# Ordering and signalling at the end of each trip of the GpSimd overflow-pair loop in the expert stage

A Trainium2 kernel in raw Bass, reviewed for correctness before it was run.

## The reference

~~~python
import math
import jax, jax.numpy as jnp
from jax import lax
import numpy as np
D_MODEL = 1024
BATCH = 1
SEQ = 512
DEPTH = 2
DEC_BATCH = 1
DEC_SEQ = 64
PAST_LEN = 128
CHUNK = 64
N_PAR_LAYERS = (DEPTH + 1) // 2
N_GM_LAYERS = DEPTH // 2
POOL_WINDOWS = (2, 4, 8, 16)
POOL_GROUPS = 4
POOL_GROUP_DIM = D_MODEL // 8
POOL_WIDTH = POOL_GROUPS * POOL_GROUP_DIM
POOL_STATE = max(POOL_WINDOWS) - 1
N_HEADS = 8
HEAD_DIM = D_MODEL // 16
N_KV_HEADS = 4
Q_PER_KV = N_HEADS // N_KV_HEADS
ATT_WIDTH = N_HEADS * HEAD_DIM
N_IDX_HEADS = 8
IDX_DIM = 64
TOPK_MAX = 256
Q_BLOCK = 128
ROPE_THETA = 500000.0
MIX_WIDTH = POOL_WIDTH + ATT_WIDTH
GM_CHUNK = 128
GM_HALF = D_MODEL
GM_GROUPS = 8
GM_GROUP_DIM = GM_HALF // GM_GROUPS
N_EXPERT_GROUPS = 4
EXPERTS_PER_GROUP = 8
N_EXPERTS = N_EXPERT_GROUPS * EXPERTS_PER_GROUP
TOPK_IN_GROUP = 2
D_EXPERT = D_MODEL // 4
MOE_BLOCK = 128
RMS_EPS = 1e-6
LN_EPS = 1e-5
kernel_name = "hybrid_pool_dsa_gmlp_hmoe_stream_step"
def rmsnorm(x, g):
    xf = x.astype(jnp.float32)
    y = xf * lax.rsqrt(jnp.mean(xf * xf, axis=-1, keepdims=True) + RMS_EPS)
    return (y * g.astype(jnp.float32)).astype(x.dtype)
def layernorm(x, g, b):
    xf = x.astype(jnp.float32)
    mu = jnp.mean(xf, axis=-1, keepdims=True)
    var = jnp.mean(jnp.square(xf - mu), axis=-1, keepdims=True)
    y = (xf - mu) * lax.rsqrt(var + LN_EPS)
    return (y * g.astype(jnp.float32) + b.astype(jnp.float32)).astype(x.dtype)
def partial_rope(x, pos):
    rd = x.shape[-1] // 4
    half = rd // 2
    inv = 1.0 / (ROPE_THETA ** (jnp.arange(half, dtype=jnp.float32) / half))
    ang = pos.astype(jnp.float32)[:, None] * inv[None, :]
    cos = jnp.cos(ang)[None, :, None, :]
    sin = jnp.sin(ang)[None, :, None, :]
    xr = x[..., :rd].astype(jnp.float32)
    x1, x2 = xr[..., :half], xr[..., half:]
    rot = jnp.concatenate([x1 * cos - x2 * sin, x2 * cos + x1 * sin], axis=-1).astype(x.dtype)
    return jnp.concatenate([rot, x[..., rd:]], axis=-1)
def pool_mixer(xp, hist, pos, w_grp, scale):
    B, T, _ = xp.shape
    full = jnp.concatenate([hist, xp], axis=1)
    cs = jnp.cumsum(full.astype(jnp.float32), axis=1)
    cs = jnp.concatenate([jnp.zeros((B, 1, POOL_WIDTH), jnp.float32), cs], axis=1)
    means = []
    for gi, w in enumerate(POOL_WINDOWS):
        sl = slice(gi * POOL_GROUP_DIM, (gi + 1) * POOL_GROUP_DIM)
        s = cs[:, POOL_STATE + 1:POOL_STATE + 1 + T, sl] - cs[:, POOL_STATE + 1 - w:POOL_STATE + 1 - w + T, sl]
        cnt = jnp.minimum(pos + 1, w).astype(jnp.float32)[None, :, None]
        means.append(s / cnt)
    mean = jnp.concatenate(means, axis=-1)
    d = (mean - xp.astype(jnp.float32)).astype(xp.dtype).reshape(B, T, POOL_GROUPS, POOL_GROUP_DIM)
    y = jnp.einsum('btgc,gcd->btgd', d, w_grp).reshape(B, T, POOL_WIDTH) * scale
    return y, full[:, -POOL_STATE:]
def dsa_block(q, qi, wi, q_pos, k_all, v_all, ki_all):
    B, Tq = q.shape[:2]
    L = k_all.shape[1]
    n_sel = min(TOPK_MAX, L // 4)
    limit = (q_pos // CHUNK + 1) * CHUNK
    admissible = jnp.arange(L)[None, :] < limit[:, None]
    sc = jnp.einsum('bthd,bsd->bths', qi, ki_all, preferred_element_type=jnp.float32)
    index = jnp.einsum('bths,bth->bts', jax.nn.relu(sc), wi.astype(jnp.float32))
    index = jnp.where(admissible[None], index, -jnp.inf)
    _, top_idx = lax.top_k(index, n_sel)
    sel_ok = top_idx < limit[None, :, None]
    k_sel = jax.vmap(lambda kb, ib: kb[ib])(k_all, top_idx)
    v_sel = jax.vmap(lambda vb, ib: vb[ib])(v_all, top_idx)
    qg = q.reshape(B, Tq, N_KV_HEADS, Q_PER_KV, HEAD_DIM)
    s = jnp.einsum('btkgd,btjkd->btkgj', qg, k_sel, preferred_element_type=jnp.float32) * (HEAD_DIM ** -0.5)
    s = jnp.where(sel_ok[:, :, None, None, :], s, -1e30)
    p = jax.nn.softmax(s, axis=-1)
    o = jnp.einsum('btkgj,btjkd->btkgd', p, v_sel.astype(jnp.float32))
    return o.reshape(B, Tq, ATT_WIDTH).astype(q.dtype)
def dsa_mixer(q, qi, wi, pos, k_all, v_all, ki_all):
    B, T = q.shape[:2]
    if T % Q_BLOCK != 0:
        return dsa_block(q, qi, wi, pos, k_all, v_all, ki_all)
    nb = T // Q_BLOCK
    def to_blocks(a):
        return jnp.swapaxes(a.reshape((B, nb, Q_BLOCK) + a.shape[2:]), 0, 1)
    def one_block(args):
        qb, qib, wib, pb = args
        return dsa_block(qb, qib, wib, pb, k_all, v_all, ki_all)
    o = lax.map(one_block, (to_blocks(q), to_blocks(qi), to_blocks(wi), pos.reshape(nb, Q_BLOCK)))
    return jnp.swapaxes(o, 0, 1).reshape(B, T, ATT_WIDTH)
def parallel_mixer(h, pos, pool_hist, past_k, past_v, past_ki, w_in, pool_w, pool_scale, w_out):
    B, T, _ = h.shape
    proj = jnp.einsum('btd,de->bte', h, w_in)
    sizes = (POOL_WIDTH, N_HEADS * HEAD_DIM, N_KV_HEADS * HEAD_DIM, N_KV_HEADS * HEAD_DIM,
             N_IDX_HEADS * IDX_DIM, IDX_DIM, N_IDX_HEADS)
    cuts = [sum(sizes[:i + 1]) for i in range(len(sizes) - 1)]
    xp, q, k, v, qi, ki, wi = jnp.split(proj, cuts, axis=-1)
    q = partial_rope(q.reshape(B, T, N_HEADS, HEAD_DIM), pos)
    k = partial_rope(k.reshape(B, T, N_KV_HEADS, HEAD_DIM), pos)
    v = v.reshape(B, T, N_KV_HEADS, HEAD_DIM)
    qi = partial_rope(qi.reshape(B, T, N_IDX_HEADS, IDX_DIM), pos)
    ki = partial_rope(ki[:, :, None, :], pos)[:, :, 0, :]
    y_pool, new_hist = pool_mixer(xp, pool_hist, pos, pool_w, pool_scale)
    if past_k is None:
        k_all, v_all, ki_all = k, v, ki
    else:
        k_all = jnp.concatenate([past_k, k], axis=1)
        v_all = jnp.concatenate([past_v, v], axis=1)
        ki_all = jnp.concatenate([past_ki, ki], axis=1)
    y_att = dsa_mixer(q, qi, wi, pos, k_all, v_all, ki_all)
    y = jnp.einsum('btc,cd->btd', jnp.concatenate([y_pool, y_att], axis=-1), w_out)
    return y, k, v, ki, new_hist
def gmlp_mixer(h, w_in, ln_g, ln_b, ws, bs, w_out):
    B, T, _ = h.shape
    z = jax.nn.gelu(jnp.einsum('btd,de->bte', h, w_in))
    u, v = z[..., :GM_HALF], z[..., GM_HALF:]
    v = layernorm(v, ln_g, ln_b)
    if T % GM_CHUNK == 0:
        n, c = T // GM_CHUNK, GM_CHUNK
    else:
        n, c = 1, T
    mask = jnp.tril(jnp.ones((c, c), dtype=bool))
    wsm = jnp.where(mask[None], ws[:, :c, :c], jnp.zeros((), ws.dtype))
    vg = v.reshape(B, n, c, GM_GROUPS, GM_GROUP_DIM)
    mixed = jnp.einsum('gts,bnsgd->bntgd', wsm, vg) + jnp.transpose(bs[:, :c])[None, None, :, :, None]
    gated = u * mixed.reshape(B, T, GM_HALF)
    return jnp.einsum('btc,cd->btd', gated, w_out), v
def routed_experts(xt, expert_id, gates, w_gate, w_up, w_down):
    N, D = xt.shape
    A = N * TOPK_IN_GROUP
    flat_e = expert_id.reshape(-1).astype(jnp.int32)
    flat_tok = jnp.arange(A, dtype=jnp.int32) // TOPK_IN_GROUP
    order = jnp.argsort(flat_e)
    e_sorted = flat_e[order]
    tok_sorted = flat_tok[order]
    gate_sorted = gates.reshape(-1)[order]
    counts = jnp.bincount(flat_e, length=N_EXPERTS)
    padded = (counts + MOE_BLOCK - 1) // MOE_BLOCK * MOE_BLOCK
    pad_end = jnp.cumsum(padded)
    pad_start = pad_end - padded
    start = jnp.cumsum(counts) - counts
    dest = pad_start[e_sorted] + jnp.arange(A, dtype=jnp.int32) - start[e_sorted]
    n_blocks = -(-A // MOE_BLOCK) + N_EXPERTS
    n_rows = n_blocks * MOE_BLOCK
    row_tok = jnp.full((n_rows,), N, dtype=jnp.int32).at[dest].set(tok_sorted)
    x_rows = jnp.concatenate([xt, jnp.zeros((1, D), xt.dtype)], axis=0)[row_tok]
    block_start = jnp.arange(n_blocks, dtype=jnp.int32) * MOE_BLOCK
    block_e = jnp.minimum(jnp.searchsorted(pad_end, block_start, side='right'), N_EXPERTS - 1)
    def expert_block(args):
        xb, e = args
        return (jax.nn.silu(xb @ w_gate[e]) * (xb @ w_up[e])) @ w_down[e]
    y_rows = lax.map(expert_block, (x_rows.reshape(n_blocks, MOE_BLOCK, D), block_e)).reshape(n_rows, D)
    y_assign = y_rows[dest] * gate_sorted[:, None].astype(y_rows.dtype)
    return jnp.zeros_like(xt).at[tok_sorted].add(y_assign)
def hier_moe(h, w_rg, w_re, w_gate, w_up, w_down):
    B, T, D = h.shape
    xt = h.reshape(B * T, D)
    N = xt.shape[0]
    lg = jnp.einsum('nd,dg->ng', xt, w_rg, preferred_element_type=jnp.float32)
    g_sel = jnp.argmax(lg, axis=-1)
    p_grp = jnp.take_along_axis(jax.nn.softmax(lg, axis=-1), g_sel[:, None], axis=-1)[:, 0]
    le = jnp.einsum('nd,de->ne', xt, w_re, preferred_element_type=jnp.float32)
    le = le.reshape(N, N_EXPERT_GROUPS, EXPERTS_PER_GROUP)
    le_g = jnp.take_along_axis(le, g_sel[:, None, None], axis=1)[:, 0]
    top_v, top_j = lax.top_k(le_g, TOPK_IN_GROUP)
    gates = p_grp[:, None] * jax.nn.softmax(top_v, axis=-1)
    expert_id = g_sel[:, None].astype(jnp.int32) * EXPERTS_PER_GROUP + top_j.astype(jnp.int32)
    return routed_experts(xt, expert_id, gates, w_gate, w_up, w_down).reshape(B, T, D)
def setup_inputs(seed: int = 0) -> dict:
    key = jax.random.key(seed)
    ks = jax.random.split(key, 24)
    f32 = jnp.float32
    in_width = (POOL_WIDTH + N_HEADS * HEAD_DIM + 2 * N_KV_HEADS * HEAD_DIM
                + N_IDX_HEADS * IDX_DIM + IDX_DIM + N_IDX_HEADS)
    def nrm(k, shape, scale):
        return jax.random.normal(k, shape, f32) * scale
    return {
        "x_prompt": nrm(ks[0], (BATCH, SEQ, D_MODEL), 1.0),
        "x_sample": nrm(ks[1], (DEC_BATCH, DEC_SEQ, D_MODEL), 1.0),
        "cache_k": nrm(ks[2], (N_PAR_LAYERS, DEC_BATCH, PAST_LEN, N_KV_HEADS, HEAD_DIM), 1.0),
        "cache_v": nrm(ks[3], (N_PAR_LAYERS, DEC_BATCH, PAST_LEN, N_KV_HEADS, HEAD_DIM), 1.0),
        "cache_idx_k": nrm(ks[4], (N_PAR_LAYERS, DEC_BATCH, PAST_LEN, IDX_DIM), 1.0),
        "state_pool": nrm(ks[5], (N_PAR_LAYERS, DEC_BATCH, POOL_STATE, POOL_WIDTH), 1.0),
        "norm_mix": 1.0 + nrm(ks[6], (DEPTH, D_MODEL), 0.05),
        "norm_ffn": 1.0 + nrm(ks[7], (DEPTH, D_MODEL), 0.05),
        "norm_final": 1.0 + nrm(ks[8], (D_MODEL,), 0.05),
        "par_w_in": nrm(ks[9], (N_PAR_LAYERS, D_MODEL, in_width), D_MODEL ** -0.5),
        "par_pool_w": nrm(ks[10], (N_PAR_LAYERS, POOL_GROUPS, POOL_GROUP_DIM, POOL_GROUP_DIM), POOL_GROUP_DIM ** -0.5),
        "par_pool_scale": 1.0 + nrm(ks[11], (N_PAR_LAYERS, POOL_WIDTH), 0.1),
        "par_w_out": nrm(ks[12], (N_PAR_LAYERS, MIX_WIDTH, D_MODEL), MIX_WIDTH ** -0.5),
        "gm_w_in": nrm(ks[13], (N_GM_LAYERS, D_MODEL, 2 * GM_HALF), D_MODEL ** -0.5),
        "gm_ln_g": 1.0 + nrm(ks[14], (N_GM_LAYERS, GM_HALF), 0.05),
        "gm_ln_b": nrm(ks[15], (N_GM_LAYERS, GM_HALF), 0.02),
        "gm_ws": nrm(ks[16], (N_GM_LAYERS, GM_GROUPS, GM_CHUNK, GM_CHUNK), GM_CHUNK ** -0.5),
        "gm_bs": 1.0 + nrm(ks[17], (N_GM_LAYERS, GM_GROUPS, GM_CHUNK), 0.1),
        "gm_w_out": nrm(ks[18], (N_GM_LAYERS, GM_HALF, D_MODEL), GM_HALF ** -0.5),
        "moe_router_group": nrm(ks[19], (DEPTH, D_MODEL, N_EXPERT_GROUPS), D_MODEL ** -0.5),
        "moe_router_expert": nrm(ks[20], (DEPTH, D_MODEL, N_EXPERTS), D_MODEL ** -0.5),
        "moe_w_gate": nrm(ks[21], (DEPTH, N_EXPERTS, D_MODEL, D_EXPERT), D_MODEL ** -0.5),
        "moe_w_up": nrm(ks[22], (DEPTH, N_EXPERTS, D_MODEL, D_EXPERT), D_MODEL ** -0.5),
        "moe_w_down": nrm(ks[23], (DEPTH, N_EXPERTS, D_EXPERT, D_MODEL), D_EXPERT ** -0.5),
    }
def reference(x_prompt, x_sample, cache_k, cache_v, cache_idx_k, state_pool,
              norm_mix, norm_ffn, norm_final,
              par_w_in, par_pool_w, par_pool_scale, par_w_out,
              gm_w_in, gm_ln_g, gm_ln_b, gm_ws, gm_bs, gm_w_out,
              moe_router_group, moe_router_expert, moe_w_gate, moe_w_up, moe_w_down):
    Bp, Tp, _ = x_prompt.shape
    Bs, Ts, _ = x_sample.shape
    past_len = cache_k.shape[2]
    pos_p = jnp.arange(Tp, dtype=jnp.int32)
    pos_s = past_len + jnp.arange(Ts, dtype=jnp.int32)
    xp, xs = x_prompt, x_sample
    kp_l, vp_l, kip_l, poolp_l = [], [], [], []
    ks_l, vs_l, kis_l, pools_l, gmv_l = [], [], [], [], []
    for layer in range(DEPTH):
        j = layer // 2
        hp = rmsnorm(xp, norm_mix[layer])
        hs = rmsnorm(xs, norm_mix[layer])
        if layer % 2 == 0:
            zero_hist = jnp.zeros((Bp, POOL_STATE, POOL_WIDTH), hp.dtype)
            yp, kp, vp, kip, poolp = parallel_mixer(hp, pos_p, zero_hist, None, None, None,
                                                    par_w_in[j], par_pool_w[j], par_pool_scale[j], par_w_out[j])
            ys, ks_, vs_, kis, pools = parallel_mixer(hs, pos_s, state_pool[j], cache_k[j], cache_v[j], cache_idx_k[j],
                                                      par_w_in[j], par_pool_w[j], par_pool_scale[j], par_w_out[j])
            kp_l.append(kp); vp_l.append(vp); kip_l.append(kip); poolp_l.append(poolp)
            ks_l.append(ks_); vs_l.append(vs_); kis_l.append(kis); pools_l.append(pools)
        else:
            yp, _ = gmlp_mixer(hp, gm_w_in[j], gm_ln_g[j], gm_ln_b[j], gm_ws[j], gm_bs[j], gm_w_out[j])
            ys, gv = gmlp_mixer(hs, gm_w_in[j], gm_ln_g[j], gm_ln_b[j], gm_ws[j], gm_bs[j], gm_w_out[j])
            gmv_l.append(gv)
        xp = xp + yp
        xs = xs + ys
        xp = xp + hier_moe(rmsnorm(xp, norm_ffn[layer]), moe_router_group[layer], moe_router_expert[layer],
                           moe_w_gate[layer], moe_w_up[layer], moe_w_down[layer])
        xs = xs + hier_moe(rmsnorm(xs, norm_ffn[layer]), moe_router_group[layer], moe_router_expert[layer],
                           moe_w_gate[layer], moe_w_up[layer], moe_w_down[layer])
    y_prompt = rmsnorm(xp, norm_final)
    y_sample = rmsnorm(xs, norm_final)
    return (y_prompt, y_sample,
            jnp.stack(kp_l), jnp.stack(vp_l), jnp.stack(kip_l), jnp.stack(poolp_l),
            jnp.stack(ks_l), jnp.stack(vs_l), jnp.stack(kis_l), jnp.stack(pools_l),
            jnp.stack(gmv_l))
_drawn_inputs = setup_inputs
def setup_inputs(seed=0):
    import zlib
    import numpy as np
    out = dict(_drawn_inputs(seed))
    spreads = {}
    factors = {'gm_ln_b': 2.868}
    for name, (base, spread) in spreads.items():
        noise = np.random.default_rng([zlib.crc32(name.encode()), seed]).standard_normal(out[name].shape)
        drawn = base * np.exp(spread * noise) if base else spread * noise
        out[name] = __import__('jax').numpy.asarray(drawn.astype(out[name].dtype))
    for name, factor in factors.items():
        out[name] = (out[name] * factor).astype(out[name].dtype)
    return out
~~~

## The kernel before

This version passed the check below.

Parts that the change does not touch are left out, as marked.

~~~python
from contextlib import ExitStack
import numpy as np
import concourse.bass as bass
from concourse import mybir
F32 = mybir.dt.float32
F32R = mybir.dt.float32r
BF16 = mybir.dt.bfloat16
I32 = mybir.dt.int32
U32 = mybir.dt.uint32
ALU = mybir.AluOpType
ACT = mybir.ActivationFunctionType
AX = mybir.AxisListType
P = 128
D = 1024
C = D // P
TP, TS = 512, 64
T = TP + TS
PAST = 128
ROWS = [P] * (TP // P) + [TS]
T0 = [P * j for j in range(len(ROWS))]
NT = len(ROWS)
PW_ = 512
NG = 4
HIST = 15
NH, NKV, HD = 8, 4, 64
NIH = 8
QKV = 1608
QC = QKV // 4
OQ, OK_, OV, OQI, OKI, OWI = 0, 512, 768, 1024, 1536, 1600
NE, EG, NGRP = 32, 8, 4
FE = 256
BLK = 64
PAIRS = NE * BLK // P
MAIN = NE * BLK
NOV = 18
NPB = PAIRS + NOV // 2 + 1
OOB = 1 << 15
TK_P, TK_S = 128, 48
NEG_ADM = -3.0e38
NEG_SEL = -3.4e38
NEG = -1.0e30
FAR = 1.0e30
LINE = HIST + TP + HIST + TS
XP0, XS0 = HIST, HIST + TP + HIST
HALF = T // 2
SCALE = HD ** -0.5
CON = {}
# ... lines 48 to 53 left out
NCON = _at
# ... lines 55 to 82 left out
def build(nc, a, out):
    es = ExitStack()
    with es:
        sb = lambda name, shape, dt=F32: es.enter_context(nc.sbuf_tensor(name, shape, dt))
        sem = lambda name: es.enter_context(nc.semaphore(name))
        ps = [es.enter_context(nc.psum_tensor(f"bank{i}", [P, 512], F32)) for i in range(8)]
        dram = lambda name, shape, dt=F32: nc.dram_tensor(name, shape, dt, kind="Internal").ap()
# ... lines 90 to 108 left out
        eps = sb("eps", [P, 3])
        cell = sb("cell", [1, 6])
        tab = sb("tab", [P, NPB, 2], I32)
        m8 = sb("m8", [P, 8])
# ... lines 113 to 137 left out
        R = cut(ring, NT * QKV).rearrange("p (j n) -> p j n", j=NT)
# ... lines 139 to 257 left out
        HALF_PAIRS = PAIRS // 2
        s_cl = [sem(f"y_loaded{j}") for j in range(NT)]
        s_cry, o_cry, o_fr = ([sem(f"{n}{l}") for l in L2] for n in ("carried", "ov_carried", "ov_rows_out"))
        o_wgu, o_wd, o_xg, o_t, o_te, o_gu = ([sem(f"ov_{n}{l}") for l in L2] for n in
                                              ("gate_up_loaded", "down_loaded", "gathered", "turned", "xT", "gate_up"))
        o_sg, o_h, o_ht, o_hte, o_d, o_y, o_sc = ([sem(f"ov_{n}{l}") for l in L2] for n in
                                                  ("silu", "hidden", "hid_turned", "hiddenT", "down", "y", "scattered"))
        IDX_TILES = [1, 2, 3, 4]
# ... lines 266 to 274 left out
        UNIT = {t: n for n, t in enumerate(t for t in tasks if t[0] not in ("turn", "index"))}
        NPRE = len(UNIT)
# ... lines 277 to 282 left out
        NU = NT * NH
# ... lines 284 to 404 left out
                dst = out[o][0, 0] if o == 4 else out[o][0, 0].rearrange("t h d -> t (h d)")
                sp.dma_start(dst.rearrange("(j p) n -> p j n", p=P), R[:, 0:4, lo:lo + w]).then_inc(s_kvo, 16)
                dst = out[o + 4][0, 0] if o == 4 else out[o + 4][0, 0].rearrange("t h d -> t (h d)")
                sp.dma_start(dst, R[0:TS, 4, lo:lo + w]).then_inc(s_kvo, 16)
            store_rows(1, 0, range(0, 3))
            sp.wait_ge(s_pv, NU)
            downs(0, 2, wdn[1], s_wd[0][1])
            store_rows(1, 0, range(3, 4))
            sp.wait_ge(s_ops, 2 * NT)
            sp.wait_ge(s_kvo, 16 * 6)
            downs(0, 0, wdn[0], s_wd[0][0])
            gate_ups(0, 2, wgu[1], s_wgu[0][1], (0,))
            store_rows(1, 0, range(4, NT))
            gate_ups(0, 2, wgu[1], s_wgu[0][1], (1,))
            third_pair(0, 1)
            store_gates(0)
            for b in range(2):
                sp.wait_ge(s_xg[0][b], 16)
            third_pair(0, 0)
            load_gain(2)
            experts(0)
            sp.wait_ge(s_moe[0], 1)
            for b in range(2):
                sp.dma_start(*((lng, a["gm_ln_g"][0].partition_broadcast(P)) if b else
                               (lnb, a["gm_ln_b"][0].partition_broadcast(P)))).then_inc(s_gml, 16)
            sp.dma_start(wsr, a["gm_ws"][0].rearrange("g t s -> t g s")).then_inc(s_gml, 16)
            load_router(1)
            load_gain(3)
            dense(9)
            sp.wait_ge(s_res, 15)
            downs(1, 0, wdn[0], s_wd[1][0])
            dense(10)
            sp.wait_ge(s_ln, NT)
            sp.dma_start(out[10][0, 0], v[0:TS, 4, :]).then_inc(s_gvo, 16)
            dense(11)
            dense(12)
            sp.wait_ge(s_gt, NT)
            sp.wait_ge(s_gu, 2 * NT)
            downs(1, 2, wdn[1], s_wd[1][1])
            third_pair(1, 1)
            store_rows(3, 1, range(0, 3))
            sp.wait_ge(s_dwf, 13)
            gate_ups(1, 0, wgu[0], s_wgu[1][0])
            store_rows(3, 1, range(3, NT))
            gate_ups(1, 2, wgu[1], s_wgu[1][1], (0,))
            third_pair(1, 0)
            store_gates(1)
            for b in range(2):
                sp.wait_ge(s_xg[1][b], 16)
            gate_ups(1, 2, wgu[1], s_wgu[1][1], (1,))
            downs(1, 4, wdn[2], s_wd[1][2])
            load_gain(4)
            experts(1)
            for j in range(NT):
                sp.wait_ge(s_h, 4 * NT + j + 1)
                dst = out[0][0, T0[j]:T0[j] + P, :] if j < 4 else out[1][0]
                sp.dma_start(dst, row(4, j)[0:ROWS[j], :]).then_inc(s_hst[j % 2], 16)
            sp.wait_ge(s_hst[0], 16 * 9)
            sp.wait_ge(s_hst[1], 16 * 6)
            sp.wait_ge(s_gvo, 16)
            sp.wait_ge(s_poo, 16 * 2)
        @block.gpsimd
        def _(pool):
            done = [0]
            def link(ins):
                done[0] += 1
                ins.then_inc(s_pc, 1)
                pool.wait_ge(s_pc, done[0])
            pool.memset(eps[:, 0:1], 1e-6).then_inc(s_eps, 1)
            pool.memset(eps[:, 1:2], 1e-5).then_inc(s_eps, 1)
            link(pool.memset(cell[:, :], 0.0))
            pool.memset(line[:, :, 0:HIST], 0.0).then_inc(s_pz, 1)
            link(pool.memset(gp[:, :, :], 0.0))
            link(pool.memset(index[:, 0, 0:P], 0.0))
            pool.memset(index[0:64, 0, 64:P], FAR).then_inc(s_m0, 1)
            pool.wait_ge(s_pev, UNIT["pool", 7] + 1)
            pool.wait_ge(s_pz, 1)
            pool.wait_ge(s_te, 1)
            for g in range(NG):
                src, w = line[:, g, :], 1
                for i in range(g + 1):
                    dst = (ta, tb)[i % 2]
                    w *= 2
                    link(pool.tensor_tensor(dst[:, w - 1:LINE], src[:, w - 1:LINE], src[:, w - 1 - w // 2:LINE - w // 2], ALU.add))
                    src = dst
                dst = (ta, tb)[(g + 1) % 2]
                pool.tensor_tensor(dst[:, XP0:XP0 + 16], src[:, XP0:XP0 + 16], c_("rcnt", NG)[:, g, :], ALU.mult)
                link(pool.tensor_scalar(dst[:, XP0 + 16:LINE], src[:, XP0 + 16:LINE], 1.0 / w, None, ALU.mult))
                pool.tensor_tensor(dT[:, g, 0:TP], dst[:, XP0:XP0 + TP], line[:, g, XP0:XP0 + TP], ALU.subtract)
                link(pool.tensor_tensor(dT[:, g, TP:T], dst[:, XS0:LINE], line[:, g, XS0:LINE], ALU.subtract))
                pool.nop().then_inc(s_dt, 1)
            def carry(signal, to, before):
                pool.wait_ge(signal, before)
                pool.tensor_tensor(cell[:, to:to + 1], cell[:, 4:5], cell[:, 5:6], ALU.add).then_inc(signal, 1)
            def take_index(dst, l, i, n):
                pool.tensor_copy(dst, tab[:, bass.ds(i, 1), :].rearrange("p a v -> p (a v)")).then_inc(s_cry[l], 1)
                carry(s_cry[l], 2 * l, 2 * n + 1)
            def gather(l, i, b, n, turned=None, signal=None):
                if turned is not None:
                    pool.wait_ge(s_xt, turned + PAIRS * l)
                take_index(gix[:, b, :], l, i, n)
                pool.indirect_dma_start(xg[:, b, :], None, h_rows[l], bass.IndirectOffsetOnAxis(ap=gix[:, b, 0:1], axis=0),
                                        bounds_check=T - 1, oob_is_err=False).then_inc(signal or s_xg[l][b], 16)
            def gate_index(l, i, b):
                pool.tensor_copy(pix[:, b, :], tab[:, bass.ds(i, 1), :].rearrange("p a v -> p (a v)")).then_inc(s_gcr[l], 1)
                carry(s_gcr[l], 2 * l, 2 * i + 1)
            def gather_gates(l, b, signal, at):
                pool.indirect_dma_start(gp[:, b, :], None, gate_rows[l], bass.IndirectOffsetOnAxis(ap=at[:, b, 1:2], axis=0),
                                        bounds_check=2 * T - 1, oob_is_err=False).then_inc(signal, 16)
            def scatter(l, i, b, n):
                pool.wait_ge(s_yea, i + 1 + PAIRS * l)
                pool.wait_ge(s_yed, i + 1 + PAIRS * l)
                take_index(six[:, b, :], l, i, n)
                pool.indirect_dma_start(y_rows[l], bass.IndirectOffsetOnAxis(ap=six[:, b, 1:2], axis=0), yb[:, b, :], None,
                                        bounds_check=2 * T - 1, oob_is_err=False).then_inc(s_sc[l][b], 16)
            def weights_low(q):
                for k in range(2):
                    pool.wait_ge(s_hi, 2 * (q - 7) + k + 1)
                    part = dw[:, q % 2, 4 * k:4 * k + 4, :]
                    pool.tensor_tensor(dwl[:, q % 2, 4 * k:4 * k + 4, :], part, high[q - 7][:, 4 * k:4 * k + 4, :].bitcast(F32),
                                       ALU.subtract).then_inc(s_lo, 1)
            def hT_low(j, written, before):
                pool.wait_ge(written, before + j + 1)
                cols = slice(T0[j], T0[j] + ROWS[j])
                pool.tensor_tensor(hTl[:, :, cols], hTf[:, :, cols], hTh[:, :, cols].bitcast(F32), ALU.subtract).then_inc(s_hl, 1)
            for l in range(2):
                pool.wait_ge(s_tabc, l + 1)
                for b in range(2):
                    pool.wait_ge(s_hst[b], 16 * ((3 - b) * (l + 1)))
                pool.wait_ge(s_tp, NT * (2 * l + 2))
                gather(l, 0, 0, 0)
                gather(l, 1, 1, 1)
                pool.wait_ge(s_gst, 32 * (l + 1))
                for b in range(2):
                    gate_index(l, b, b)
                    gather_gates(l, b, s_gp[b], pix)
                def step(i, b):
                    gather(l, i + 2, b, 2 * i + 2, i + 1)
                    scatter(l, i, b, 2 * i + 3)
                    gate_index(l, i + 2, b)
                    gather_gates(l, b, s_gp[b], pix)
                with pool.Fori(0, PAIRS // 2 - 1) as r:
                    step(2 * r, 0)
                    step(2 * r + 1, 1)
                gather(l, PAIRS, 0, 2 * PAIRS - 2, PAIRS - 1, o_xg[l])
                scatter(l, PAIRS - 2, 0, 2 * PAIRS - 1)
                gate_index(l, PAIRS, 0)
                gather_gates(l, 0, o_gp[l], pix)
                scatter(l, PAIRS - 1, 1, 2 * PAIRS)
                pool.wait_ge(s_ovf, l + 1)
                npairs = pool.value_load(ovf[0:1, NOV + 1:NOV + 2], min_val=0, max_val=NOV // 2)
                with pool.If(npairs > 0):
                    pool.tensor_tensor(cell[:, 2 * l + 1:2 * l + 2], cell[:, 4:5], cell[:, 5:6], ALU.add).then_inc(o_cry[l], 1)
                    pool.wait_ge(s_sc[l][0], 16 * PAIRS // 2)
                    pool.nop().then_inc(o_fr[l], 1)
                    with pool.Fori(0, npairs) as m:
                        pool.wait_ge(o_t[l], m + 1)
                        carry(o_cry[l], 2 * l + 1, 7 * m + 1)
                        pool.tensor_copy(gix[:, 0, :], tab[:, bass.ds(m + PAIRS + 1, 1), :].rearrange("p a v -> p (a v)")).then_inc(o_cry[l], 1)
                        carry(o_cry[l], 2 * l + 1, 7 * m + 3)
                        pool.indirect_dma_start(xg[:, 0, :], None, h_rows[l], bass.IndirectOffsetOnAxis(ap=gix[:, 0, 0:1], axis=0),
                                                bounds_check=T - 1, oob_is_err=False).then_inc(o_xg[l], 16)
                        pool.wait_ge(o_y[l], 2 * m + 2)
                        carry(o_cry[l], 2 * l + 1, 7 * m + 4)
                        pool.tensor_copy(six[:, 0, :], tab[:, bass.ds(m + PAIRS, 1), :].rearrange("p a v -> p (a v)")).then_inc(o_cry[l], 1)
                        carry(o_cry[l], 2 * l + 1, 7 * m + 6)
                        pool.indirect_dma_start(y_rows[l], bass.IndirectOffsetOnAxis(ap=six[:, 0, 1:2], axis=0), yb[:, 0, :], None,
                                                bounds_check=2 * T - 1, oob_is_err=False).then_inc(o_sc[l], 16)
                        pool.wait_ge(o_sc[l], 16 * m + 16)
                        pool.wait_ge(o_xg[l], 16 * m + 32)
                        gather_gates(l, 0, o_gp[l], gix)
                        pool.wait_ge(o_gp[l], 16 * m + 32)
                        carry(o_cry[l], 2 * l + 1, 7 * m + 7)
                        pool.nop().then_inc(o_fr[l], 1)
                with pool.Else():
                    pass
                for b in range(2):
                    pool.wait_ge(s_sc[l][b], 16 * PAIRS // 2)
                pool.wait_ge(o_xg[l], 16)
                pool.wait_ge(o_gp[l], 16)
                pool.nop().then_inc(s_moe[l], 1)
                def add_rows(j, k):
                    src = y_rows[l][2 * T0[j]:2 * (T0[j] + ROWS[j]), :].rearrange("(p k) n -> p k n", k=2)[:, k, :]
                    pool.dma_start(x[0:ROWS[j], j, :], src, accum_op=ALU.add).then_inc(s_cl[j], 16)
                add_rows(0, 0)
                for j in range(NT):
                    if j + 1 < NT:
                        add_rows(j + 1, 0)
                    pool.wait_ge(s_cl[j], 32 * l + 16)
                    add_rows(j, 1)
                if l == 0:
                    weights_low(7)
                    for j in range(NT):
                        hT_low(j, s_ht, 2 * NT)
                    for q in range(8, 12):
                        weights_low(q)
                    for j in range(NT):
                        hT_low(j, s_gte, 0)
                    weights_low(12)
        @block.scalar
        def _(act):
            def copy(dst, src, scale=1.0):
                return act.activation(dst, src, ACT.Copy, scale=scale)
            def split(q):
                act.wait_ge(s_dw[q % 2], 16 * (q // 2 + 1))
                if q in (8, 9):
                    act.wait_ge(s_res, 15)
                elif q > 9:
                    act.wait_ge(s_dwf, q - 1)
                for k in range(2):
                    copy(high[q - 7][:, 4 * k:4 * k + 4, :], dw[:, q % 2, 4 * k:4 * k + 4, :]).then_inc(s_hi, 1)
            def turned(j, dsts, low=None, at=None):
                low = 2 * (j % 2) if low is None else low
                at = T0[j] if at is None else at
                for dst in dsts:
                    for k in range(2):
                        ins = copy(dst[:, 4 * k:4 * k + 4, at:at + ROWS[j]],
                                   ps[low + k][:, :].rearrange("p (c t) -> p c t", c=4)[:, :, 0:ROWS[j]])
                return ins
            def square(n, j, before):
                if n == 0:
                    act.wait_ge(s_xl[j], 16)
                else:
                    act.wait_ge(s_res, before)
                act.activation(junk[0:ROWS[j], :], x[0:ROWS[j], j, :], ACT.Square, scale=D ** -0.5,
                               accum_out=st[0:ROWS[j], j:j + 1]).then_inc(s_ssq, 1)
                act.wait_ge(s_ssq, NT * n + j + 1)
                act.activation(st[0:ROWS[j], 5 + j:6 + j], st[0:ROWS[j], j:j + 1], ACT.Sqrt, bias=eps[0:ROWS[j], 0:1]).then_inc(s_rs, 1)
            def hT_copy(n, j, low=None):
                act.wait_ge(s_tp, NT * n + j + 1)
                if n in (1, 3):
                    turned(j, (hTn,), low, 0).then_inc(s_ht, 1)
                else:
                    turned(j, (hTh, hTf) if n == 2 else (hT,), low).then_inc(s_ht, 1)
            def norm(n):
                before = lambda j: [0, 10, 15, 25, 30][n] - NT + j + 1
                ahead = n % 2 == 0
                if ahead:
                    square(n, 0, before(0))
                for j in range(NT):
                    if not ahead:
                        square(n, j, before(j))
                    elif j + 1 < NT:
                        square(n, j + 1, before(j + 1))
                    if n < 4:
                        hT_copy(n, j)
            act.wait_ge(s_eps, 2)
            act.activation(eps[:, 2:3], eps[:, 0:1], ACT.Sqrt)
            norm(0)
            def proj_copy(q, j):
                n = UNIT["proj", q, j]
                acc = unit_bank(n)
                act.wait_ge(s_pps, n + 1)
                if ROWS[j] == P:
                    copy(R[:, j, order(q):order(q) + QC], acc[:, 0:QC]).then_inc(s_pev, 1)
                else:
                    h = QC // 2
                    copy(R[0:TS, j, order(q):order(q) + h], acc[0:TS, 0:h])
                    copy(R[0:TS, j, order(q) + h:order(q) + QC], acc[TS:P, 0:h]).then_inc(s_pev, 1)
            def heads_turned(j):
                act.wait_ge(s_tt, j + 7)
                b0 = ps[0][:, :].rearrange("p (a n) -> p a n", a=4)
                b1 = ps[1][:, :].rearrange("p (a n) -> p a n", a=4)
                copy(qT[:, :, T0[j]:T0[j] + ROWS[j]], b0[:, :, 0:ROWS[j]], -SCALE)
                dst = kT[:, :, T0[j]:T0[j] + P] if j < 4 else kTs[:, :, PAST:PAST + TS]
                copy(dst, b1[:, :, 0:ROWS[j]]).then_inc(s_te, 1)
            for task in tasks:
                if task[0] == "proj":
                    proj_copy(task[1], task[2])
                elif task[0] == "pool":
                    m = task[1]
                    g, n = m // 2, UNIT[task]
                    act.wait_ge(s_pps, n + 1)
                    acc = unit_bank(n)
                    if m % 2 == 0:
                        copy(line[:, g, XP0:XP0 + HALF], acc[:, 0:HALF]).then_inc(s_pev, 1)
                    else:
                        copy(line[:, g, XP0 + HALF:XP0 + TP], acc[:, 0:TP - HALF])
                        copy(line[:, g, XS0:LINE], acc[:, TP - HALF:HALF]).then_inc(s_pev, 1)
                elif task[0] == "state":
                    n = UNIT[task]
                    act.wait_ge(s_pps, n + 1)
                    act.wait_ge(s_dt, NG)
                    copy(pool_out[task[1]][0:HIST, :], unit_bank(n)[0:HIST, :]).then_inc(s_pev, 1)
                elif task[0] == "map":
                    g, n = task[1], UNIT[task]
                    act.wait_ge(s_pps, n + 1)
                    act.wait_ge(s_small, 32)
                    acc = unit_bank(n)
                    if g < NG:
                        copy(R[:, 0:4, OQI + P * g:OQI + P * (g + 1)], acc[:, :].rearrange("p (j t) -> p j t", j=4),
                             pscale[:, g:g + 1]).then_inc(s_pev, 1)
                    else:
                        for k in range(NG):
                            ins = copy(heads_in[4][k][:, 0:TS], acc[:, TS * k:TS * (k + 1)], pscale[:, k:k + 1])
                        ins.then_inc(s_pev, 1)
                elif task[0] == "turn":
                    i = task[1]
                    if i == 6:
                        heads_turned(0)
                        continue
                    act.wait_ge(s_tt, i + 1)
                    b0 = ps[0][:, :].rearrange("p (a n) -> p a n", a=4)
                    b1 = ps[1][:, :].rearrange("p (a n) -> p a n", a=4)
                    if i == 0:
                        copy(kiTs[:, 0:PAST], b0[:, 0, :])
                        copy(line[:, :, XS0 - HIST:XS0], ps[0][:, 128:192].rearrange("p (g n) -> p g n", g=4)[:, :, 0:HIST])
                        copy(kTs[:, :, 0:PAST], b1).then_inc(s_te, 1)
                    else:
                        j = i - 1
                        copy(qiT[:, :, T0[j]:T0[j] + ROWS[j]], b0[:, :, 0:ROWS[j]])
                        dst = kiT[:, T0[j]:T0[j] + P] if j < 4 else kiTs[:, PAST:PAST + TS]
                        copy(dst, b1[:, 0, 0:ROWS[j]]).then_inc(s_te, 1)
                else:
                    u = task[1]
                    b = IDX_TILES[u // NIH]
                    act.wait_ge(s_is, u + 1)
                    if u >= 8:
                        act.wait_ge(s_ia, u - 7)
                    act.activation(rl[0:ROWS[b], u % 8, 0:nkeys(b)], ps[2 + u % 2][0:ROWS[b], 0:nkeys(b)],
                                   ACT.Relu).then_inc(s_ie, 1)
            def exp(u):
                b = u // NH
                n, r = nkeys(b), ROWS[b]
                act.wait_ge(s_sm, u + 1)
                act.activation(sm[0:r, u % 4, 0:n], sm[0:r, u % 4, 0:n], ACT.Exp, bias=st[0:r, 20 + u % 4:21 + u % 4],
                               scale=-1.0, accum_out=st[0:r, 10 + u % 4:11 + u % 4]).then_inc(s_ex, 1)
            def probsT(u):
                b = u // NH
                act.wait_ge(s_ptp, u + 1)
                if u == 0:
                    act.wait_ge(s_poo, 32)
                if u >= 2:
                    act.wait_ge(s_pv, u - 1)
                src, dst = (z.rearrange("p (c n) -> p c n", c=4) for z in (ps[u % 2][:, :], pT[:, u % 2, :]))
                if b < 4:
                    copy(dst[:, 0:b + 1, :], src[:, 0:b + 1, :]).then_inc(s_pte, 1)
                else:
                    copy(dst[:, 0, 0:TS], src[:, 0, 0:TS])
                    copy(dst[0:TS, 1, 0:TS], src[0:TS, 1, 0:TS]).then_inc(s_pte, 1)
            def heads(g):
                b, k = g // NKV, g % NKV
                act.wait_ge(s_pv, 2 * g + 2)
                copy(heads_in[b][4 + k][:, 0:ROWS[b]], ps[4][:, 0:ROWS[b]]).then_inc(s_oe, 1)
# ... lines 749 to 772 left out
            def experts(l):
# ... lines 774 to 806 left out
                with act.If(npairs > 0):
                    with act.Fori(0, npairs) as m:
# ... lines 809 to 814 left out
                        act.wait_ge(o_d[l], m + 2)
                        act.wait_ge(o_fr[l], m + 1)
                        act.wait_ge(o_gp[l], 16 * m + 16)
                        copy(yb[:, 0, 512:1024], ps[7][:, :], gp[:, 0, :]).then_inc(o_y[l], 1)
# ... lines 819 to 863 left out
        def _(dve):
# ... lines 865 to 869 left out
            def inverse_root(r, square, root, e, dst):
                link(dve.reciprocal(dst, root))
                link(dve.scalar_tensor_tensor(st[0:r, 60:61], square, e, dst, ALU.add, ALU.mult))
                link(dve.tensor_scalar(st[0:r, 60:61], st[0:r, 60:61], dst, 3.0, ALU.mult, ALU.subtract))
                link(dve.scalar_tensor_tensor(dst, st[0:r, 60:61], -0.5, dst, ALU.mult, ALU.mult))
# ... lines 875 to 891 left out
            def rope(j, lo, nh, dup, dst_n):
# ... lines 893 to 902 left out
                dve.tensor_tensor(x1, t[0], t[1], ALU.subtract)
                link(dve.tensor_tensor(x2, t[2], t[3], ALU.add))
                if j >= 2:
                    dve.wait_ge(s_tt, dst_n - 1)
# ... lines 907 to 929 left out
            def index_add(b, lo=0, hi=NIH):
                r, n = ROWS[b], nkeys(b)
                acc = index[0:r, b, 0:n]
                for h in range(lo, hi):
# ... lines 934 to 938 left out
                    else:
                        dve.scalar_tensor_tensor(acc, rl[0:r, u % 8, 0:n], wi, acc, ALU.mult, ALU.add).then_inc(s_ia, 1)
                    dve.wait_ge(s_ia, u + 1)
            def top_k(b):
# ... lines 943 to 963 left out
            def masked(u):
# ... lines 965 to 973 left out
                dve.tensor_tensor_reduce(sm[0:r, u % 4, 0:n], ps[2 + u % 2][0:r, 0:n], index[0:r, b, 0:n], 1.0, 3.0e38,
                                         ALU.add, ALU.min, st[0:r, 20 + u % 4:21 + u % 4]).then_inc(s_sm, 1)
            def normed(u):
                b = u // NH
# ... lines 978 to 982 left out
            def tile_add(n):
# ... lines 984 to 988 left out
                if r == P:
                    dve.tensor_tensor(xs, xs, acc[0:r, :], ALU.add).then_inc(s_res, 1)
                else:
                    dve.tensor_tensor(xs[:, 0:256], xs[:, 0:256], acc[0:r, 0:256], ALU.add)
                    dve.tensor_tensor(xs[:, 256:512], xs[:, 256:512], acc[r:P, 0:256], ALU.add).then_inc(s_res, 1)
            masked(0)
            masked(1)
# ... lines 996 to 1018 left out
            def dense_out(k):
# ... lines 1020 to 1022 left out
                for n in range(2 * NT):
# ... lines 1024 to 1026 left out
                    xs = x[0:r, j, hf * 512:hf * 512 + 512]
                    dve.tensor_tensor(xs, xs, out_bank(n)[0:r, :], ALU.add).then_inc(s_res, 1)
                    if hf:
                        norm_tile(2 * k + 1, j)
            def route(l):
# ... lines 1032 to 1037 left out
                link(dve.tensor_scalar(igp, lg4, 0.0, float(NGRP), ALU.is_lt, ALU.mult))
                link(dve.tensor_tensor(igp, igp, c_("iota")[:, 0:NGRP].unsqueeze(1).to_broadcast([P, NT, NGRP]), ALU.add))
                link(dve.tensor_reduce(igf, igp, AX.X, ALU.min))
                link(dve.tensor_tensor(lem, bc("egrp"), igf.to_broadcast([P, NT, NE]), ALU.not_equal))
                link(dve.scalar_tensor_tensor(lem, lem, NEG, ls[:, :, 4:36], ALU.mult, ALU.add))
                for j in range(NT):
                    ins = dve.max(me[:, j, :], lem[:, j, :])
# ... lines 1045 to 1052 left out
                link(ins)
                dve.tensor_tensor(mbf, oh[0], oh[1], ALU.add).then_inc(s_m, 1)
                dve.wait_ge(s_cnt, l + 1)
                link(dve.tensor_scalar(cnti, ps[5][:, 160:192], float(BLK - 1), None, ALU.add))
                link(dve.tensor_scalar(cnti, cnti, 6, None, ALU.logical_shift_right))
                link(dve.tensor_scalar(nov, cnti, -1.0, 0.0, ALU.add, ALU.max))
                link(dve.tensor_tensor_scan(inc, c_("ones")[:, 0:NE], nov, 0.0, ALU.mult, ALU.add))
                link(dve.tensor_tensor(dlt, inc, nov, ALU.subtract))
                link(dve.tensor_scalar(dlt, dlt, float(BLK), float(MAIN - BLK), ALU.mult, ALU.add))
                link(dve.tensor_tensor(dlt, dlt, c_("base"), ALU.subtract))
                pp = ps[5][:, 0:160].rearrange("p (j n) -> p j n", j=NT)
                link(dve.scalar_tensor_tensor(slt, pp, float(BLK), dlt.unsqueeze(1).to_broadcast([P, NT, NE]), ALU.is_ge, ALU.mult))
                link(dve.tensor_tensor(slt, slt, pp, ALU.add))
                link(dve.tensor_tensor(slt, slt, bc("base"), ALU.add))
                for k in range(2):
                    ins = dve.tensor_tensor(slo[k], slt, oh[k], ALU.mult)
                link(ins)
                for k in range(2):
                    ins = dve.tensor_reduce(slf[:, :, k:k + 1], slo[k], AX.X, ALU.add)
                link(ins)
                slot_i = slf.rearrange("p j k -> p (j k)")
# ... lines 1074 to 1087 left out
                dve.tensor_scalar(tab[:, :, :], ps[5][:, 192:192 + 2 * NPB].rearrange("p (q v) -> p q v", v=2), float(OOB), None,
                                  ALU.add).then_inc(s_tabc, 1)
                link(dve.tensor_tensor(ov1, c_("iota")[:, 0:NOV].unsqueeze(2).to_broadcast([P, NOV, NE]), inc.unsqueeze(1).to_broadcast([P, NOV, NE]), ALU.is_ge))
                link(dve.tensor_reduce(ov2[:, 0:NOV].unsqueeze(2), ov1, AX.X, ALU.add))
                link(dve.tensor_scalar(ov2[:, 0:NOV], ov2[:, 0:NOV], float(NE - 1), None, ALU.min))
                link(dve.tensor_copy(ov2[:, NOV:NOV + 1], inc[:, NE - 1:NE]))
                link(dve.tensor_scalar(ov2[:, NOV + 1:NOV + 2], inc[:, NE - 1:NE], 1.0, None, ALU.add))
                link(dve.tensor_copy(ovf[:, :], ov2))
                dve.tensor_scalar(ovf[:, NOV + 1:NOV + 2], ovf[:, NOV + 1:NOV + 2], 1, None, ALU.logical_shift_right).then_inc(s_ovf, 1)
                dve.wait_ge(s_ge, l + 1)
                link(dve.tensor_reduce(gdf[:, :, 0:1], gex, AX.X, ALU.add))
                link(dve.tensor_scalar(gdf[:, :, 1:2], gsm[:, :, 1:2], 1.0, None, ALU.add))
                link(dve.tensor_tensor(gdf[:, :, 0:1], gdf[:, :, 0:1], gdf[:, :, 1:2], ALU.mult))
                link(dve.reciprocal(gates[:, :, 0:1], gdf[:, :, 0:1]))
                dve.tensor_tensor(gates[:, :, 1:2], gates[:, :, 0:1], gsm[:, :, 1:2], ALU.mult).then_inc(s_gat, 1)
                dve.wait_ge(s_gat, l + 1)
            def experts(l):
# ... lines 1105 to 1125 left out
                with dve.If(npairs > 0):
                    with dve.Fori(0, npairs) as m:
# ... lines 1128 to 1131 left out
                        dve.wait_ge(o_d[l], m + 2)
                        dve.wait_ge(o_fr[l], m + 1)
                        dve.wait_ge(o_gp[l], 16 * m + 16)
                        dve.tensor_scalar(yb[:, 0, 0:512], ps[6][:, :], gp[:, 0, :], None, ALU.mult).then_inc(o_y[l], 1)
                with dve.Else():
                    pass
            def combine(l, j):
                r = ROWS[j]
                dve.wait_ge(s_cl[j], 32 * (l + 1))
                dve.nop().then_inc(s_res, 1)
            route(0)
            experts(0)
# ... lines 1144 to 1150 left out
            for j in range(NT):
# ... lines 1152 to 1161 left out
                inverse_root(r, st[0:r, 37 + 2 * j:38 + 2 * j], st[0:r, 46 + j:47 + j], 1e-5, st[0:r, 51 + j:52 + j])
                dve.scalar_tensor_tensor(v[0:r, j, :], v[0:r, j, :], st[0:r, 51 + j:52 + j], lnb[0:r, :], ALU.mult, ALU.add).then_inc(s_ln, 1)
            def mix_out(j):
                r = ROWS[j]
# ... lines 1166 to 1170 left out
                for k in range(2):
                    ins = dve.tensor_tensor(v[0:r, j, k * 512:k * 512 + 512].rearrange("p (g n) -> p g n", g=4),
                                            ps[2 * (j % 2) + k][0:r, :].rearrange("p (g n) -> p g n", g=4),
                                            gbias[0:r, 4 * k:4 * k + 4].unsqueeze(2).to_broadcast([r, 4, P]), ALU.add)
                ins.then_inc(s_mxe, 1)
                dve.wait_ge(s_mxe, j + 1)
# ... lines 1177 to 1192 left out
        def _(pe):
# ... lines 1194 to 1216 left out
            def plain_steps(bank, q, j, w, left, signal, n):
                r = ROWS[j]
                for c in range(C):
# ... lines 1220 to 1223 left out
                    if c == C - 1:
                        ins.then_inc(signal, 1)
                        if j == NT - 1:
                            pe.wait_ge(signal, n + 1)
                            pe.nop().then_inc(s_dwf, 1)
                    yield
            def proj_steps(q, j):
# ... lines 1231 to 1251 left out
            for task in tasks:
# ... lines 1253 to 1259 left out
                elif task[0] == "pool":
# ... lines 1261 to 1269 left out
                    if m == 7:
                        pe.wait_ge(s_pps, n + 1)
                        pe.nop().then_inc(s_dwf, 1)
                elif task[0] == "state":
                    k, n = task[1], UNIT[task]
# ... lines 1275 to 1419 left out
            def dense_out(k, ready):
                for n in range(2 * NT):
# ... lines 1422 to 1429 left out
                    if j == NT - 1:
                        pe.wait_ge(s_ops, 10 * k + n + 1)
                        pe.nop().then_inc(s_dwf, 1)
                    if n > NT + 1:
                        logits(k, j - 2)
# ... lines 1435 to 1458 left out
            def experts(l):
# ... lines 1460 to 1512 left out
                pe.wait_ge(s_dd, PAIRS - 1 + PAIRS * l)
                pe.nop().then_inc(o_d[l], 1)
                pair(PAIRS - 1, 1, PAIRS // 2, 0, PAIRS // 2, last=True)
                pe.wait_ge(s_ovf, l + 1)
# ... lines 1517 to 1541 left out
            def gm_in(n):
# ... lines 1543 to 1551 left out
                if j == NT - 1:
                    pe.wait_ge(s_gps, n + 1)
                    pe.nop().then_inc(s_dwf, 1)
            def mix(j):
                r = ROWS[j]
# ... lines 1557 to 1591 left out
_INS = ["x_prompt", "x_sample", "cache_k", "cache_v", "cache_idx_k", "state_pool", "norm_mix", "norm_ffn", "norm_final",
        "par_w_in", "par_pool_w", "par_pool_scale", "par_w_out", "gm_w_in", "gm_ln_g", "gm_ln_b", "gm_ws", "gm_bs",
        "gm_w_out", "moe_router_group", "moe_router_expert", "moe_w_gate", "moe_w_up", "moe_w_down"]
_OUTS = [(1, TP, D), (1, TS, D), (1, 1, TP, NKV, HD), (1, 1, TP, NKV, HD), (1, 1, TP, HD), (1, 1, HIST, PW_),
         (1, 1, TS, NKV, HD), (1, 1, TS, NKV, HD), (1, 1, TS, HD), (1, 1, HIST, PW_), (1, 1, TS, D)]
def kernel(**inputs):
# ... lines 1598 to 1602 left out
    for name in _INS + ["con"]:
        arr = np.ascontiguousarray(con if name == "con" else inputs[name])
        arrays[f"in_{name}"] = arr
        args[name] = nc.dram_tensor(f"in_{name}", arr.shape, mybir.dt.from_np(arr.dtype), kind="ExternalInput").ap()
    outs = [nc.dram_tensor(f"out_{i}", shape, F32, kind="ExternalOutput").ap() for i, shape in enumerate(_OUTS)]
# ... lines 1608 to 1611 left out
~~~

## The change

In the overflow loop, the last carry on `o_cry` now runs once the scatter and the next token gather have landed, ahead of the gate gather. Every indirect DMA in the trip is then preceded by a carry. When the gates have arrived, a real GpSimd instruction signals `o_fr` in place of a sequencer nop, so the "rows free" signal comes from a completed engine operation. The count of seven `o_cry` increments per trip is meant to stay the same.

~~~diff
--- before.py
+++ after.py
@@ -571,12 +571,12 @@
                         pool.indirect_dma_start(y_rows[l], bass.IndirectOffsetOnAxis(ap=six[:, 0, 1:2], axis=0), yb[:, 0, :], None,
                                                 bounds_check=2 * T - 1, oob_is_err=False).then_inc(o_sc[l], 16)
                         pool.wait_ge(o_sc[l], 16 * m + 16)
                         pool.wait_ge(o_xg[l], 16 * m + 32)
+                        carry(o_cry[l], 2 * l + 1, 7 * m + 7)
                         gather_gates(l, 0, o_gp[l], gix)
                         pool.wait_ge(o_gp[l], 16 * m + 32)
-                        carry(o_cry[l], 2 * l + 1, 7 * m + 7)
-                        pool.nop().then_inc(o_fr[l], 1)
+                        pool.tensor_tensor(cell[:, 2 * l + 1:2 * l + 2], cell[:, 4:5], cell[:, 5:6], ALU.add).then_inc(o_fr[l], 1)
                 with pool.Else():
                     pass
                 for b in range(2):
                     pool.wait_ge(s_sc[l][b], 16 * PAIRS // 2)
~~~

## The check

The check is the build for the chip, then a run in the instruction-level simulator with its race detector on. The run must end, and the outputs must be finite and agree with the reference within bounds. The ways it can end:

A. it passes
B. a data race: two accesses to the same memory (SBUF, PSUM or DRAM) that nothing orders, a PSUM bank conflict among them
C. a semaphore race: a wait that different increments can meet, or an increment or clear that is not ordered with a wait and can change what the wait sees
D. deadlock or hang: instructions wait on each other for ever, whether the build finds the cycle, the simulator stops, or the run times out
E. NaN or inf turns up in an output or on the way
F. wrong values: finite, but they differ from the reference by more than the check allows
G. a read of memory that was never written or still holds another tile's data, or an access out of bounds
H. the build refuses the kernel: no space, an operand or instruction that the hardware rules do not allow, or a check of the builder such as low-precision accumulation
I. the chip stops the program with an error

## The review, before the run

**Counts on `o_cry`.** The add before the loop makes it 1. In trip m the carries at 7m+1, 7m+3, 7m+4, 7m+6 and 7m+7 each add one, and so do the two index copies. The trip therefore ends at 7m+8, which is the next trip's 7(m+1)+1. Moving the last carry does not change this, and only GpSimd waits on `o_cry`. No deadlock.

**Counts on `o_fr`.** The nop before the loop gives 1 and each trip adds one. ScalarE and VectorE wait for m+1. Trip m's increment follows `pool.wait_ge(o_y[l], 2 * m + 2)`, and both engines raise `o_y` only after their `o_fr` wait. No increment can meet the wrong wait.

**`yb`, `gp`, `gix`, `six`.**
- `yb` is free after `pool.wait_ge(o_sc[l], 16 * m + 16)`, which still precedes the `o_fr` increment.
- `gp[:, 0, :]` is overwritten only after the `o_y` wait, so its readers are done. The new gates are awaited at 16m+32 before `o_fr` rises, and the consumers also wait on `o_gp`.
- `gix` was copied at count 7m+3 and waited for long before `gather_gates`. Its next overwrite follows the `o_gp` wait.
- `six` is protected by the `o_sc` wait.

All safe.

**`cell[:, 2l+1]`.** This is the place that deserves the least trust. Until now every write of this word in the loop was made by `carry`, which first waits for the previous writer's increment. For example, `carry(o_cry[l], 2 * l + 1, 7 * m + 4)` waits for exactly the carry before it. The new line, `pool.tensor_tensor(cell[:, 2 * l + 1:2 * l + 2], ...).then_inc(o_fr[l], 1)`, writes the same word with no such wait.

In trip 0 the moved carry waits for 7, issues its add and will bring `o_cry` to 8. Nothing waits for 8 before the new add. Between the two stand only the gate gather and `pool.wait_ge(o_gp[l], 16 * m + 32)`.

That wait proves the DMA landed. It does not prove that an earlier engine instruction finished. The file itself treats a GpSimd DMA as unordered after an earlier GpSimd write, since it waits for the `gix` copy at 7m+3 before the gather that reads it. The two adds are therefore an unordered write-after-write on one word.

With a second trip there is another pair. The opening carry waits for 7m+8, which the moved carry satisfies, so the new add is not awaited before it. `o_t` at m+2 comes from the tensor engine's turn of the gathered rows, and no visible line makes it depend on `o_fr`.

The GPSIMD Engine Reference of the Trainium skill says completion gates only whatever waits on an instruction's semaphore and does not hold back the next Pool instruction. Both adds touch partition 0 and store 0 + 0, so the numbers cannot change. What is at stake is the race detector.

Its view of same-engine writes shows in the design. The overflow path has its own column `2 * l + 1` although the main path's column would otherwise serve. The overlapping `index` memset is linked as well. The shared column `2 * l` in `gate_index` stays ordered because the wait on the later `pix` copy also covers the earlier add. The new code has no such intervening engine instruction.

**Does the loop run?** It runs when some expert receives more than 64 rows. The mean is 1152 / 32 = 36. Layer 0 routes almost uniformly. In layer 1 the gMLP output carries a component common to all tokens (mean of gelu about 0.28, `gm_bs` about 1), roughly 0.2 of a router logit's spread. That puts the largest expert near 60, so overflow is about even from the arithmetic. The unconditional prefetch of pair `PAIRS` suggests that overflow was seen. One overflow pair is enough for the first conflict. If neither layer overflows, the changed lines never execute and the run passes.

**Build and numerics.** The operands are the same one-element fp32 slices that `carry` uses, and `cell` is zeroed and linked at the start. Nothing new in shape, dtype or initialisation.

Chances: A 0.41, B 0.48, C 0.05, D 0.02, E 0.005, F 0.015, G 0.005, H 0.01, I 0.005.

Forecast: B

## The result

The version failed with a data race.

~~~text
RaceCondition: Single-core race (core 0)
WRITE(cell) without proper synchronization with prior op WRITE(cell) which is Pool instruction #380, but this WRITE is only synchronized with Pool instructions through #378.
Prior Instruction I-1161 :  PL TensorTensor wait:S[ov_carried1]>=R[Pool_tmp_1158] out=[dt.float32@cell_set+3:[[6, 1], [1, 1]]] in=[dt.float32@cell_set+4:[[6, 1], [1, 1]], dt.float32@cell_set+5:[[6, 1], [1, 1]]] op=AluOpType.add  update:S[ov_carried1]++1
Current Instruction I-1166 :  PL TensorTensor wait:S[ov_gates1]>=R[Pool_tmp_1155] out=[dt.float32@cell_set+3:[[6, 1], [1, 1]]] in=[dt.float32@cell_set+4:[[6, 1], [1, 1]], dt.float32@cell_set+5:[[6, 1], [1, 1]]] op=AluOpType.add  update:S[ov_rows_out1]++1
~~~

## The repair

A later version passed the same check. Against the failing version:

~~~diff
--- before.py
+++ after.py
@@ -569,19 +569,19 @@
                         pool.tensor_copy(six[:, 0, :], tab[:, bass.ds(m + PAIRS, 1), :].rearrange("p a v -> p (a v)")).then_inc(o_cry[l], 1)
                         carry(o_cry[l], 2 * l + 1, 7 * m + 6)
                         pool.indirect_dma_start(y_rows[l], bass.IndirectOffsetOnAxis(ap=six[:, 0, 1:2], axis=0), yb[:, 0, :], None,
                                                 bounds_check=2 * T - 1, oob_is_err=False).then_inc(o_sc[l], 16)
                         pool.wait_ge(o_sc[l], 16 * m + 16)
                         pool.wait_ge(o_xg[l], 16 * m + 32)
                         carry(o_cry[l], 2 * l + 1, 7 * m + 7)
                         gather_gates(l, 0, o_gp[l], gix)
                         pool.wait_ge(o_gp[l], 16 * m + 32)
-                        pool.tensor_tensor(cell[:, 2 * l + 1:2 * l + 2], cell[:, 4:5], cell[:, 5:6], ALU.add).then_inc(o_fr[l], 1)
+                        pool.tensor_copy(pix[:, 1, :], gix[:, 1, :]).then_inc(o_fr[l], 1)
                 with pool.Else():
                     pass
                 for b in range(2):
                     pool.wait_ge(s_sc[l][b], 16 * PAIRS // 2)
                 pool.wait_ge(o_xg[l], 16)
                 pool.wait_ge(o_gp[l], 16)
                 pool.nop().then_inc(s_moe[l], 1)
                 def add_rows(j, k):
                     src = y_rows[l][2 * T0[j]:2 * (T0[j] + ROWS[j]), :].rearrange("(p k) n -> p k n", k=2)[:, k, :]
~~~

## Why

The fault is one line of the change: `pool.tensor_tensor(cell[:, 2 * l + 1:2 * l + 2], cell[:, 4:5], cell[:, 5:6], ALU.add).then_inc(o_fr[l], 1)`. It writes the word that every `carry(o_cry[l], 2 * l + 1, ...)` in the loop also writes, and nothing before it waits for the last of those carries.

The message matches this. Both instructions write `cell_set+3`, which is column 2 * l + 1 for l = 1. The prior one waits on `ov_carried1` and increments it, so it is a carry of the overflow loop. The current one waits on `ov_gates1` and increments `ov_rows_out1`, so it is the new add.

The message does not print the carry's threshold, but elimination gives it. Each carry waits for the exact count reached by all earlier increments. `carry(o_cry[l], 2 * l + 1, 7 * m + 7)` therefore proves that every earlier carry of the loop has finished. Only its own add, which takes `o_cry` from 7m+7 to 7m+8, is still unproved.

The order of events within a trip is this:

1. The carry waits for 7m+7 and issues its add.
2. `gather_gates(l, 0, o_gp[l], gix)` issues a DMA.
3. `pool.wait_ge(o_gp[l], 16 * m + 32)` waits for that DMA alone.
4. The new add writes the same word.

A landed DMA is not a completion signal for the carry's add. This agrees with the tool's report that the write is synchronized only through #378 while the prior write is #380.

The repair changes one line. The signal now comes from `pool.tensor_copy(pix[:, 1, :], gix[:, 1, :]).then_inc(o_fr[l], 1)`, which does not touch `cell`. The carry's write no longer has a second, unordered write of the same word behind it, so this removes the race and does not merely hide it. `o_fr` still rises once per trip from an engine instruction.

The copied data is not used. `gate_index(l, 1, 1)` rewrites `pix[:, 1, :]` before the next gate gather that reads that slot. Within the loop only `gix[:, 0, :]` is written, so the copy's source is stable there. In a following trip, the carries after the opening one wait on Pool instructions issued after the copy before the copy runs again.

The carry's add is one half of the reported pair, but moving it is not by itself the fault, since it stays where it is in the version that passes. The version before the change also passed, with the carry last and a `pool.nop()` raising `o_fr`.

Adding only `pool.wait_ge(o_cry[l], 7 * m + 8)` before the new add would close the reported pair. If the loop makes a second trip, it would, as far as the lines shown tell, leave a second one, because the next trip's opening carry waits for the same 7m+8, which the new add does not raise. That variant was not run, and the second pair was not reported by any run.

The evidence does not settle how many trips the loop makes. The report names layer 1 only. That is consistent with layer 0 having had no overflow, but no count is printed.

## On a chip

No harm to the values is to be expected. In the code shown both writes store `cell[:, 4:5]` plus `cell[:, 5:6]`, which are zeroed at the start and only read afterwards, so either order leaves 0. The Trainium skill's GPSIMD Engine Reference gives both writes on partition 0 to the same core; the missing ordering is real as code, but with this data only the checker is known to object (not run on a chip).

## The review in hindsight

The review was right about letter, line and pair. The deciding step was to ask what the wait between the two adds proves: "That wait proves the DMA landed. It does not prove that an earlier engine instruction finished." Counting `o_cry` then showed that nothing waits for the last carry before the new add, which is the pair the tool reported.

It gave B only 0.48 against 0.41 for a pass. The hesitation was over whether the overflow loop runs at all, estimated as "about even from the arithmetic". That depends on the drawn inputs, and the run showed that layer 1 enters the loop. The second conflict it predicted, with the next trip's opening carry, is neither confirmed nor refuted by the one report.

One argument was indirect: that the separate column `2 * l + 1` shows how the detector treats same-engine writes. The firmer evidence was the pattern, before the change, of every `carry` on `o_cry` waiting for the increment of the writer before it.

## What to carry to other kernels

When a sequencer instruction that only signals is replaced by an engine instruction, treat the new instruction's output as a new write and find what orders it against every other reader and writer of those bytes. Program order on GpSimd is not enough: the Trainium skill says completion gates only what waits on the semaphore. A wait for a DMA issued later does not by itself cover an engine write issued earlier. Here even a dummy word that receives the same value from both writes was reported as a race.
